# A change to a kernel

A Trainium2 kernel in raw Bass. Each change is traced through the code before it is run; then its result is given, and at the end why.

## The inputs

From the reference program:

~~~python
D_MODEL = 2048
BATCH = 1
SEQ = 256
DEPTH = 1
SSM_EXPAND = 2
SSM_D_INNER = SSM_EXPAND * D_MODEL
SSM_HEAD_DIM = 64
SSM_HEADS = SSM_D_INNER // SSM_HEAD_DIM
SSM_GROUPS = 8
SSM_HEADS_PER_GROUP = SSM_HEADS // SSM_GROUPS
SSM_STATE = 128
SSM_CONV = 4
SSM_CHUNK = 256
SSM_CONV_CH = SSM_D_INNER + 2 * SSM_GROUPS * SSM_STATE
ATT_HEAD_DIM = 64
ATT_HEADS = D_MODEL // (2 * ATT_HEAD_DIM)
ATT_QK = 2 * ATT_HEADS * ATT_HEAD_DIM
ATT_V = ATT_HEADS * 2 * ATT_HEAD_DIM
Q_BLOCK = 128
ROPE_THETA = 10000.0
FFN_HIDDEN = (((8 * D_MODEL + 2) // 3 + 255) // 256) * 256
IN_SIZES = (SSM_D_INNER, SSM_CONV_CH, SSM_HEADS, ATT_QK, ATT_QK, ATT_V, D_MODEL, D_MODEL)
IN_TOTAL = sum(IN_SIZES)
NORM_EPS = 1e-6
SUBLN_EPS = 1e-5
kernel_name = "hybrid_gated_ssd_diffattn_swiglu"
_drawn_inputs = setup_inputs
def setup_inputs(seed: int = 0) -> dict:
    key = jax.random.key(seed)
    ks = jax.random.split(key, 24)
    f32 = jnp.float32
    L = DEPTH
    def normal(k, shape, scale):
        return jax.random.normal(k, shape, f32) * scale
    dt0 = jnp.exp(jax.random.uniform(ks[5], (L, SSM_HEADS), f32, math.log(1e-3), math.log(1e-1)))
    return {
        'x': normal(ks[0], (BATCH, SEQ, D_MODEL), 1.0),
        'mix_norm_w': 1.0 + normal(ks[1], (L, D_MODEL), 0.02),
        'w_in': normal(ks[2], (L, D_MODEL, IN_TOTAL), D_MODEL ** -0.5),
        'conv_w': normal(ks[3], (L, SSM_CONV, SSM_CONV_CH), SSM_CONV ** -0.5),
        'conv_b': normal(ks[4], (L, SSM_CONV_CH), 0.02),
        'dt_bias': dt0 + jnp.log(-jnp.expm1(-dt0)),
        'a_log': jnp.log(jax.random.uniform(ks[6], (L, SSM_HEADS), f32, 1.0, 16.0)),
        'd_skip': 1.0 + normal(ks[7], (L, SSM_HEADS), 0.02),
        'ssm_norm_w': 1.0 + normal(ks[8], (L, SSM_D_INNER), 0.02),
        'w_ssm_proj': normal(ks[9], (L, SSM_D_INNER, D_MODEL), SSM_D_INNER ** -0.5),
        'q_norm_w': 1.0 + normal(ks[10], (L, ATT_HEAD_DIM), 0.02),
        'k_norm_w': 1.0 + normal(ks[11], (L, ATT_HEAD_DIM), 0.02),
        'lambda_q1': normal(ks[12], (L, ATT_HEAD_DIM), 0.1),
        'lambda_k1': normal(ks[13], (L, ATT_HEAD_DIM), 0.1),
        'lambda_q2': normal(ks[14], (L, ATT_HEAD_DIM), 0.1),
        'lambda_k2': normal(ks[15], (L, ATT_HEAD_DIM), 0.1),
        'subln_w': 1.0 + normal(ks[16], (L, 2 * ATT_HEAD_DIM), 0.02),
        'w_attn_proj': normal(ks[17], (L, ATT_V, D_MODEL), ATT_V ** -0.5),
        'w_out': normal(ks[18], (L, D_MODEL, D_MODEL), D_MODEL ** -0.5),
        'ffn_norm_w': 1.0 + normal(ks[19], (L, D_MODEL), 0.02),
        'w_ffn_gate': normal(ks[20], (L, D_MODEL, FFN_HIDDEN), D_MODEL ** -0.5),
        'w_ffn_up': normal(ks[21], (L, D_MODEL, FFN_HIDDEN), D_MODEL ** -0.5),
        'w_ffn_down': normal(ks[22], (L, FFN_HIDDEN, D_MODEL), FFN_HIDDEN ** -0.5),
    }
def setup_inputs(seed=0):
    import zlib
    import numpy as np
    out = dict(_drawn_inputs(seed))
    spreads = {}
    factors = {'conv_b': 4.219,
     'd_skip': 8.0,
     'ssm_norm_w': 5.824,
     'q_norm_w': 6.723,
     'k_norm_w': 7.165,
     'lambda_q2': 8.0,
     'subln_w': 7.018,
     'ffn_norm_w': 4.587}
    for name, (base, spread) in spreads.items():
        noise = np.random.default_rng([zlib.crc32(name.encode()), seed]).standard_normal(out[name].shape)
        drawn = base * np.exp(spread * noise) if base else spread * noise
        out[name] = __import__('jax').numpy.asarray(drawn.astype(out[name].dtype))
    for name, factor in factors.items():
        out[name] = (out[name] * factor).astype(out[name].dtype)
    return out
~~~

## The kernel

This version passes the check below. Parts that the changes do not touch are left out, as marked.

~~~python
from contextlib import ExitStack, contextmanager
import concourse.bass as bass
import numpy as np
from concourse import mybir
F32 = mybir.dt.float32
F32R = mybir.dt.float32r
BF16 = mybir.dt.bfloat16
ALU = mybir.AluOpType
ACT = mybir.ActivationFunctionType
AX = mybir.AxisListType.X
P = 128
T = 256
TT = T // P
D = 2048
KD = D // P
DI = 2 * D
KI = DI // P
HS = 64
HP = 64
G = 8
HG = HS // G
NS = 128
TAPS = 4
XBC = DI + 2 * G * NS
NA = 16
DH = 64
STARTED = 2
FF = 5632
KF = FF // P
CW = 512
CT = CW // P
UK = 2
RING = 4
LEAD = 4
UPC = KD // UK
WARM_START, WARM_TILE, WARM_UNIT = 8, 4, 3
H_STEPS = ((4, 5), (6,), (7,), (), (), (), (), ())
H_UNITS = ((2, 3), (4, 5), (6,), (7,), (), (), (), ())
X_PIECES = ((0, 1), (1, 2), (2, 4), (4, 6), (6, 8))
SETS = KD // (2 * UK)
SEVEN = 2
RAWS = 4 * SETS
PRODUCTS = ("P1", "P2", "P3", "P5", "P7", "P6", "P4")
FIRST7 = 4 * SEVEN
AFTER7 = FIRST7 + len(PRODUCTS)
OPERANDS = RAWS + len(PRODUCTS) - 4
RAW_SLOT = (0, 3, 2, 0, 1, 2, 3)
S1, S2, S3, S4 = 0, 1, 2, 3
COL_Z = 0
COL_X = DI
COL_BC = COL_X + DI
COL_DT = COL_X + XBC
COL_Q = COL_DT + HS
COL_K = COL_Q + D
COL_V = COL_K + D
COL_GS = COL_V + D
COL_GA = COL_GS + D
NORM_EPS = 1e-6
SUBLN_EPS = 1e-5
LAM_INIT = 0.8 - 0.6 * float(np.exp(-0.3 * 0))
MASKED = -1e30
MAX, SUM, INVERSE, RATIO, SQUARES, SCRATCH, RSTD, ATT_COLUMNS = 0, 4, 8, 12, 14, 16, 18, 32
C_ID, C_TRI, C_MASK_SL, C_MASK_QK, C_ROPE = 0, P, 2 * P, 3 * P, 4 * P
C_ALL = C_ROPE + TT * 2 * DH
R_CONV = 2 * (XBC // P)
R_MIX, R_BIAS = 0, KD
R_FFN, R_SSM = R_BIAS + XBC // P, R_BIAS + XBC // P + KD
R_SUB = R_SSM + KI
R_ALL = R_SUB + 1
# ... lines 70 to 72 left out
    row, col = np.arange(P)[:, None], np.arange(P)[None, :]
# ... lines 74 to 82 left out
        at = C_ROPE + t * 2 * DH
# ... lines 84 to 86 left out
    def __init__(self):
        self.base, self.n, self.slot = 0, 0, 0
    def step(self, k=1):
        self.n += k
        self.slot += k
        return self.base + self.n
    def now(self, k=0):
        return self.base + self.n + k
@contextmanager
def repeat(engine, times, counts):
    before = [t.n for t, _ in counts]
    with engine.Fori(0, times) as i:
        for (t, per), n in zip(counts, before):
            t.base, t.n = i * per + n, 0
        yield i
        for t, per in counts:
            assert t.n == per, (t.n, per)
    for (t, per), n in zip(counts, before):
        t.base, t.n = 0, n + times * per
def layer(nc, x, mix_norm_w, w_in, conv_w, conv_b, dt_bias, a_log, d_skip, ssm_norm_w, w_ssm_proj,
# ... lines 107 to 109 left out
    with ctx:
        base = -(-nc.sbuf_base // 64) * 64
        def at(name, kb, shape, dtype=F32):
            return nc.alloc_sbuf_tensor_at(name, shape, dtype, offset=base + int(kb * 1024))
        def sem(name):
            return ctx.enter_context(nc.semaphore(name))
        w_raw = at("w_raw", 0, [P, RING, UK, CW])
        w_hi = at("w_hi", 16, [P, RING, UK, CW], F32R)
        w_lo = at("w_lo", 32, [P, RING, UK, CW], F32R)
        h_hi = at("h_hi", 48, [P, KD, T], F32R)
        h_lo = at("h_lo", 64, [P, KD, T], F32R)
        x2T_hi = at("x2T_hi", 48, [P, KD, T], F32R)
        x2T_lo = at("x2T_lo", 64, [P, KD, T], F32R)
# ... lines 123 to 136 left out
        (x_ss, x_scratch, x_rstd, y_ss, y_scratch, y_scale, x2_sums, x2_scratch, x2_scale, lam_dots, lam_parts) = (
            small[:, TT * n:TT * (n + 1)] for n in range(11))
# ... lines 139 to 174 left out
        after = at("after", 201, [P, P])
# ... lines 176 to 190 left out
        x2 = at("x2", 183, [P, TT, D])
        a_hi = at("a_hi", 87, [P, KF, T], F32R)
        a_lo = at("a_lo", 131, [P, KF, T], F32R)
        gate_f = at("gate_f", 175, [P, TT, CW])
        up_f = at("up_f", 179, [P, TT, CW])
        x2_sq = at("x2_sq", 87, [P, TT, D])
        s_hi = at("s_hi", 199, [P, 4, UK, P], F32R)
        s_lo = at("s_lo", 203, [P, 4, UK, P], F32R)
        h_sum = at("h_sum", 175, [P, 2 * UK, T])
        s_sum = at("s_sum", 179, [P, 4, UK, P])
        out_row = at("out_row", 175, [P, 2, TT, CW])
        acs_dram = nc.dram_tensor("acs_scratch", (HS, T), F32, kind="Internal").ap()
        acc = [ctx.enter_context(nc.psum_tensor(f"acc{p}", [P, 2, CW], F32)) for p in range(2)]
        side = ctx.enter_context(nc.psum_tensor("side", [P, 4, CW], F32))
        raw_in = [sem(f"raw_in{r}") for r in range(RING)]
        hi_ready = sem("hi_ready")
        lo_ready = sem("lo_ready")
        mm_done = sem("mm_done")
        acc_free = [sem(f"acc_free{p}") for p in range(2)]
# ... lines 210 to 213 left out
        dve_step, pool_step = sem("dve_step"), sem("pool_step")
# ... lines 215 to 240 left out
        y_hi_ready, y_lo_ready, y_added = sem("y_hi_ready"), sem("y_lo_ready"), sem("y_added")
        m_ready, m_T, m_hi_ready, m_lo_ready = sem("m_ready"), sem("m_T"), sem("m_hi_ready"), sem("m_lo_ready")
        x2_in, x2_ready, x2_T, x2_hi_ready, x2_lo_ready = (sem(n) for n in (
            "x2_in", "x2_ready", "x2_T", "x2_hi_ready", "x2_lo_ready"))
        x2_ss, x2_rstd = sem("x2_ss"), sem("x2_rstd")
        s_summed, s_hi_ready, s_lo_ready = sem("s_summed"), sem("s_hi_ready"), sem("s_lo_ready")
        weights_summed, p1_ready, mids_free, gates_summed = (sem(n) for n in ("weights_summed", "p1_ready", "mids_free", "gates_summed"))
        gate_f_ready, a_ready, a_T, a_hi_ready, a_lo_ready = (sem(n) for n in (
            "gate_f_ready", "a_ready", "a_T", "a_hi_ready", "a_lo_ready"))
        early_rows, out_done_act = sem("early_rows"), sem("out_done_act")
        out_ready, out_done = sem("out_ready"), [sem(f"out_done{p}") for p in range(2)]
        block = ctx.enter_context(nc.Block())
        conv_rows = conv_w[0].rearrange("j (m p) -> (j m) p", p=P)
        @block.sync
        def _(sp):
            unit = Tally()
            def load(source, row_tile, col):
                r = unit.slot % RING
                if not (unit.n < RING and isinstance(unit.base, int)):
                    sp.wait_ge(lo_ready, unit.now(1 - RING))
                src = source[0, row_tile * P:(row_tile + UK) * P, bass.ds(col, CW)]
                sp.dma_start(w_raw[:, r], src.rearrange("(k p) n -> p k n", p=P)).then_inc(raw_in[r], 16)
                unit.step()
            def chunk(source, col, units=UPC):
                for u in range(units):
                    load(source, u * UK, col)
# ... lines 267 to 326 left out
            with repeat(sp, FF // CW, [(unit, OPERANDS)]) as i:
                for s in range(SETS):
# ... lines 329 to 333 left out
                    else:
                        for source, row in ((w_ffn_gate, first), (w_ffn_gate, second), (w_ffn_up, first), (w_ffn_up, second)):
                            load(source, row, i * CW)
            def store(c):
                for t in range(TT):
                    sp.wait_ge(out_ready, TT * c + t + 1)
                    sp.dma_start(out[0, t * P:(t + 1) * P, c * CW:(c + 1) * CW], out_row[:, c % 2, t]).then_inc(out_done[c % 2], 16)
            for c in range(D // CW):
                for u in range(KF // UK):
                    load(w_ffn_down, u * UK, c * CW)
                    if c and u == KF // UK // 2:
                        store(c - 1)
            c = D // CW - 1
            sp.wait_ge(out_ready, TT * c + 1)
            sp.dma_start(out[0, 0:P, c * CW:(c + 1) * CW], out_row[:, c % 2, 0]).then_inc(out_done[c % 2], 16)
            sp.wait_ge(out_ready, TT * c + 3)
            sp.dma_start(out[0, P:T, c * CW + CW // 2:(c + 1) * CW], out_row[:, c % 2, 1, CW // 2:CW]).then_inc(out_done[c % 2], 16)
            for p in range(2):
                sp.wait_ge(out_done[p], 16 * TT * D // CW // 2)
        @block.scalar
        def _(act):
# ... lines 355 to 363 left out
            def split_hi(extra=0, held=RING):
                s, r = unit.n - extra, unit.slot % RING
                act.wait_ge(raw_in[r], unit.base * (16 // RING) + 16 * (s // RING + 1))
                if not (isinstance(unit.base, int) and s < RING):
                    act.wait_ge(mm_done, unit.now(1 - held))
                nc.scalar.activation(w_hi[:, r], w_raw[:, r], ACT.Copy).then_inc(hi_ready, 1)
                unit.step()
            def chunk_done():
                act.wait_ge(mm_done, unit.now(-LEAD))
            def sums(p):
                return acc[p][:].rearrange("p b (n t) -> p (b n) t", t=T)
# ... lines 375 to 429 left out
            def side_columns():
                return side[:, 2:4].rearrange("p b (n t) -> p (b n) t", t=T)
            def conv_first_taps(source, tile, buf, n):
                return nc.scalar.activation(buf, source, ACT.Identity, bias=cols[:, bass.ds(tile + (R_BIAS + n), 1)],
                                            scale=taps[:, TAPS - 1, bass.ds(tile + n, 1)])
# ... lines 435 to 608 left out
            def product_hi(i):
                act.wait_ge(a_T, i + 1)
                nc.scalar.activation(a_hi[:, bass.ds(i * CT, CT)], side[:, 0:2].rearrange("p b (n t) -> p (b n) t", t=T),
                                     ACT.Copy).then_inc(a_hi_ready, 1)
            def operand_hi(i, at):
                if at == OPERANDS:
                    unit.slot = 0
                if FIRST7 <= at < AFTER7:
                    n = at - FIRST7
                    source = RAW_SLOT[n]
                    if n < 3:
                        act.wait_ge(raw_in[source], raw.now(RAWS // 2) * (16 // RING) + 16)
                    else:
                        act.wait_ge(weights_summed, i * 4 + (n - 2))
                else:
                    nth = at if at < FIRST7 else at - (OPERANDS - RAWS)
                    source = nth % RING
                    act.wait_ge(raw_in[source], raw.now(nth - source) * (16 // RING) + 16)
                held = RING if at < OPERANDS else (3, 3, 3, 7)[at - OPERANDS]
                act.wait_ge(mm_done, unit.now(1 - held))
                nc.scalar.activation(w_hi[:, unit.slot % RING], w_raw[:, source], ACT.Copy).then_inc(hi_ready, 1)
                unit.step()
            def ffn_pair(i, head):
                for at in range(OPERANDS):
                    operand_hi(i, at + LEAD)
                    if head and at == 1:
                        act.wait_ge(s_summed, 1)
                        nc.scalar.activation(s_hi[:], s_sum[:], ACT.Copy).then_inc(s_hi_ready, 1)
                    if head and at == 2:
                        residual_hi(3)
                    if head and at in (3, 4):
                        t = at - 3
                        nc.scalar.activation(x2_sq[:, t], x2[:, t], ACT.Square, accum_out=x2_sums[:, t:t + 1]).then_inc(x2_ss, 1)
                    if not head and at == 3:
                        product_hi(i - 1)
                    if at == FIRST7 + 1:
                        act.wait_ge(mm_done, unit.now(-LEAD - 1))
                        if not head:
                            act.wait_ge(a_ready, i)
                        nc.scalar.activation(gate_f[:, 0], side[:, 2], ACT.Copy).then_inc(p1_ready, 1)
                    if at == AFTER7 + 1:
                        if head:
                            act.wait_ge(x2_rstd, 1)
                        act.wait_ge(gates_summed, i + 1)
                        nc.scalar.activation(gate_f[:, 0], gate_f[:, 0], ACT.Silu, scale=x2_scale[:, 0:1])
                        nc.scalar.activation(up_f[:, 1], up_f[:, 1], ACT.Silu, scale=x2_scale[:, 1:2]).then_inc(gate_f_ready, 1)
                raw.step(RAWS)
            raw = Tally()
            raw.n = unit.n - LEAD
            ffn_pair(0, True)
            with repeat(act, FF // CW - 1, [(unit, OPERANDS), (raw, RAWS)]) as i:
                ffn_pair(i + 1, False)
            for n in range(4 * (KF // UK) - LEAD):
                split_hi(unit.n - LEAD - n - raw.n)
                if n == 2:
                    product_hi(FF // CW - 1)
            c = D // CW - 1
            act.wait_ge(out_ready, TT * c + 2)
            nc.scalar.dma_start(out[0, P:T, c * CW:c * CW + CW // 2], out_row[:, c % 2, 1, 0:CW // 2]).then_inc(out_done_act, 16)
            act.wait_ge(out_done_act, 16)
        @block.vector
        def _(dve):
            unit, own = Tally(), Tally()
            def link(instruction):
                instruction.then_inc(dve_step, 1)
                dve.wait_ge(dve_step, own.step())
            def split_lo():
                r = unit.slot % RING
                dve.wait_ge(hi_ready, unit.now(1))
                nc.vector.tensor_tensor(w_lo[:, r], w_raw[:, r], w_hi[:, r].bitcast(F32), ALU.subtract).then_inc(lo_ready, 1)
                unit.step()
            def chunk_done():
                dve.wait_ge(mm_done, unit.now(-LEAD))
            def sums(p):
                return acc[p][:].rearrange("p b (n t) -> p (b n) t", t=T)
            nc.vector.memset(ones[:], 1.0).then_inc(ones_ready, 1)
# ... lines 685 to 727 left out
            def per_head(tile):
                return tile.rearrange("p t (h d) -> p t h d", d=DH)
# ... lines 730 to 771 left out
            def side_columns():
                return side[:, 2:4].rearrange("p b (n t) -> p (b n) t", t=T)
# ... lines 774 to 1035 left out
            def product_lo(i):
                dve.wait_ge(a_hi_ready, i + 1)
                cut = bass.ds(i * CT, CT)
                nc.vector.tensor_tensor(a_lo[:, cut], side[:, 0:2].rearrange("p b (n t) -> p (b n) t", t=T),
                                        a_hi[:, cut].bitcast(F32), ALU.subtract).then_inc(a_lo_ready, 1)
# ... lines 1041 to 1060 left out
            def weights_sum(at, one, other):
                return nc.vector.tensor_tensor(w_raw[:, at], w_raw[:, one], w_raw[:, other], ALU.add).then_inc(weights_summed, 1)
            def ffn_pair(i, head):
                for at in range(OPERANDS):
                    operand_lo(at + LEAD)
                    if head and at == 0:
                        stationary_sums()
                    if head and at == 2:
                        dve.wait_ge(s_hi_ready, 1)
                        nc.vector.tensor_tensor(s_lo[:], s_sum[:], s_hi[:].bitcast(F32), ALU.subtract).then_inc(s_lo_ready, 1)
                    if head and at == 3:
                        residual_lo(D // CW - 1)
                    if not head and at == 3:
                        product_lo(i - 1)
                    if at == FIRST7 - LEAD:
                        dve.wait_ge(raw_in[1], raw.now(RAWS // 2) * (16 // RING) + 16)
                        weights_sum(0, 0, 1)
                    if at == FIRST7 - LEAD + 2:
                        weights_sum(1, 1, 2)
                        dve.wait_ge(weights_summed, i * 4 + 2)
                        weights_sum(2, 0, 2)
                    if at == FIRST7 - LEAD + 3:
                        dve.wait_ge(weights_summed, i * 4 + 3)
                        weights_sum(3, 2, 3)
                    if at == AFTER7 - 2:
                        dve.wait_ge(mm_done, unit.now(-LEAD))
                        dve.wait_ge(p1_ready, i + 1)
                        if not head:
                            dve.wait_ge(a_T, i)
                        link(nc.vector.tensor_tensor(up_f[:, 0], side[:, 1], gate_f[:, 0], ALU.subtract))
                        link(nc.vector.tensor_tensor(up_f[:, 1], up_f[:, 0], side[:, 3], ALU.subtract))
                    if at == AFTER7 - 1:
                        nc.vector.tensor_tensor(up_f[:, 0], side[:, 0], up_f[:, 0], ALU.add)
                        nc.vector.tensor_tensor(gate_f[:, 1], side[:, 0], up_f[:, 1], ALU.add).then_inc(mids_free, 1)
                    if at == AFTER7:
                        dve.wait_ge(mm_done, unit.now(1 - LEAD))
                        nc.vector.tensor_tensor(gate_f[:, 0], acc[0][:, 0], gate_f[:, 0], ALU.add)
                        nc.vector.tensor_tensor(up_f[:, 1], acc[0][:, 1], up_f[:, 1], ALU.subtract).then_inc(gates_summed, 1)
                        dve.wait_ge(gates_summed, i + 1)
                        nc.vector.sem_inc(acc_free[0], 1)
                    if at == OPERANDS - 2:
                        dve.wait_ge(mm_done, unit.now(1 - LEAD))
                        dve.wait_ge(mids_free, i + 1)
                        nc.vector.tensor_tensor(up_f[:, 0], acc[1][:, 0], up_f[:, 0], ALU.add)
                        link(nc.vector.tensor_tensor(gate_f[:, 1], acc[1][:, 1], gate_f[:, 1], ALU.add))
                        nc.vector.sem_inc(acc_free[1], 1)
                if head:
                    dve.wait_ge(x2_rstd, 1)
                dve.wait_ge(gate_f_ready, i + 1)
                nc.vector.scalar_tensor_tensor(out=up_f[:, 0], in0=up_f[:, 0], scalar=x2_scale[:, 0:1], in1=gate_f[:, 0],
                                               op0=ALU.mult, op1=ALU.mult)
                nc.vector.scalar_tensor_tensor(out=up_f[:, 1], in0=gate_f[:, 1], scalar=x2_scale[:, 1:2], in1=up_f[:, 1],
                                               op0=ALU.mult, op1=ALU.mult).then_inc(a_ready, 1)
                raw.step(RAWS)
            raw = Tally()
            raw.n = unit.n - LEAD
            ffn_pair(0, True)
            with repeat(dve, FF // CW - 1, [(unit, OPERANDS), (raw, RAWS), (own, 3)]) as i:
                ffn_pair(i + 1, False)
            for c in range(D // CW):
                final = c == D // CW - 1
                for u in range(KF // UK - (LEAD if final else 0)):
                    split_lo()
                    if c == 0 and u == 3:
                        product_lo(FF // CW - 1)
                if final:
                    dve.wait_ge(out_done[c % 2], 16 * TT)
                    dve.wait_ge(early_rows, 1)
                    for first, last in ((0, 0), (0, CW // 2), (CW // 2, CW)):
                        t = 1 if last else 0
                        if last == CW // 2:
                            dve.wait_ge(mm_done, unit.now(0))
                        part = slice(first, last if t else CW)
                        nc.vector.tensor_tensor(out_row[:, c % 2, t, part], acc[c % 2][:, t, part],
                                                x2[:, t, c * CW + first:c * CW + (last if t else CW)], ALU.add).then_inc(out_ready, 1)
                    continue
                dve.wait_ge(mm_done, unit.now(-LEAD))
                if c >= 2:
                    dve.wait_ge(out_done[c % 2], 16 * TT)
                cut = slice(c * CW, (c + 1) * CW)
                for t in range(TT):
                    nc.vector.tensor_tensor(out_row[:, c % 2, t], acc[c % 2][:, t], x2[:, t, cut], ALU.add).then_inc(out_ready, 1)
                dve.wait_ge(out_ready, TT * (c + 1))
                nc.vector.sem_inc(acc_free[c % 2], 1)
        @block.gpsimd
        def _(pool):
            own = Tally()
            def rsqrt(out, mean_of, sums_at, tmp, eps):
                n = sums_at.shape[1]
                nc.gpsimd.tensor_tensor(tmp, sums_at, constant[1 / mean_of][:, 0:n], ALU.mult).then_inc(pool_step, 1)
                pool.wait_ge(pool_step, own.step())
                nc.gpsimd.tensor_tensor(tmp, tmp, constant[eps][:, 0:n], ALU.add).then_inc(pool_step, 1)
                pool.wait_ge(pool_step, own.step())
                return nc.gpsimd.tensor_tensor(out, tmp, power[:, 0:n], ALU.pow)
            pool.wait_ge(ones_ready, 1)
            nc.gpsimd.affine_select(ident, ones[:], [[-1, P]], ALU.is_equal, 0.0, base=0, channel_multiplier=1).then_inc(ident_ready, 1)
            constant = {}
            for n, value in enumerate((1 / D, 1 / DH, 1 / (2 * DH), 1 / CW, NORM_EPS, SUBLN_EPS)):
                constant[value] = pool_constants[:, n]
                nc.gpsimd.memset(constant[value], value)
            nc.gpsimd.memset(power, -0.5).then_inc(pool_step, 1)
            pool.wait_ge(pool_step, own.step())
            for t in range(TT):
# ... lines 1164 to 1179 left out
            def tail(g):
                pool.wait_ge(y_squared, g + 1)
                rsqrt(y_scale, CW, y_ss, y_scratch, SUBLN_EPS).then_inc(y_rstd, 1)
# ... lines 1183 to 1186 left out
            def group(g):
# ... lines 1188 to 1198 left out
                last.then_inc(skip_ready, 1)
            pool.wait_ge(const_in, 16)
            pool.wait_ge(acs_ready, 2)
            pool.dma_start(acs_dram[:], acsT[:]).then_inc(acs_out, 16)
            pool.wait_ge(acs_out, 16)
            loads(0)
            group(0)
            with repeat(pool, G - 1, [(own, 2)]) as i:
                pool.wait_ge(decay_exp, i * 2 + 2)
                loads(i + 1)
                tail(i)
                group(i + 1)
            tail(G - 1)
            pool.wait_ge(x2_ss, TT)
            rsqrt(x2_scale, D, x2_sums, x2_scratch, NORM_EPS).then_inc(x2_rstd, 1)
        @block.tensor
        def _(pe):
            unit, pair = Tally(), Tally()
            def rows_unit(p, k0, stat_hi, stat_lo, first, last):
                r = unit.slot % RING
                pe.wait_ge(lo_ready, unit.step())
                for kk in range(UK):
                    for t in range(TT):
                        cut = slice(t * P, (t + 1) * P)
                        for n, (a, w) in enumerate(((stat_hi, w_hi), (stat_hi, w_lo), (stat_lo, w_hi))):
                            done = nc.tensor.matmul(acc[p][:, t], a[:, k0 + kk, cut], w[:, r, kk], start=first and kk == n == 0,
                                                    stop=last and kk == UK - 1 and n == 2)
                done.then_inc(mm_done, 1)
            def chunk(p, hi, lo, units=UPC, between=None):
                pe.wait_ge(acc_free[p], pair.now(1))
                for u in range(units):
                    rows_unit(p, u * UK, hi, lo, u == 0, u == units - 1)
                    if between is not None:
                        between(u)
                if p:
                    pair.step()
            def transpose(out_at, in_):
                return nc.tensor.transpose(out_at, in_, ident)
            def keep_warm(times):
                for _ in range(times):
                    nc.tensor.matmul(acc[1][:, 0, 0:P], ones[:], ones[:], start=True, stop=True)
# ... lines 1240 to 1273 left out
            def vectors_between(u):
                if u == 4:
                    vector_columns()
# ... lines 1277 to 1410 left out
            def tail_between(g):
                def between(u):
                    if u in (2, 3):
                        y_products(g, u - 2)
                return between
# ... lines 1416 to 1453 left out
            def last_columns(u):
                if u == 0:
                    y_columns(G - 1)
# ... lines 1457 to 1465 left out
            def ssm_between(c):
                def between(u):
                    if c and u == 3:
                        merged_columns(c - 1)
                return between
# ... lines 1471 to 1490 left out
            for c in range(D // CW):
                chunk(c % 2, m_hi, m_lo, between=out_between(c))
            def products_columns(i):
                pe.wait_ge(a_ready, i + 1)
                pe.wait_ge(mids_free, i + 1)
                for n in range(CT):
                    for t in range(TT):
                        at_col = (n % 2) * T + t * P
                        last = transpose(side[:, n // 2, at_col:at_col + P], up_f[:, t, n * P:(n + 1) * P])
                last.then_inc(a_T, 1)
            def one_product(out_at, hi_of, lo_of, first, last):
                r = unit.slot % RING
                pe.wait_ge(lo_ready, unit.step())
                for kk in range(UK):
                    for n, (a, w) in enumerate(((hi_of(kk), w_hi), (hi_of(kk), w_lo), (lo_of(kk), w_hi))):
                        done = nc.tensor.matmul(out_at, a, w[:, r, kk], start=first and kk == n == 0, stop=last and kk == UK - 1 and n == 2)
                done.then_inc(mm_done, 1)
            def seven_products():
                k = 2 * UK * SEVEN
                def block(n, t):
                    cut = slice(t * P, (t + 1) * P)
                    return [lambda kk, x=x: x[:, k + n * UK + kk, cut] for x in (x2T_hi, x2T_lo)]
                def sums(n):
                    return [lambda kk, s=s: s[:, n, kk] for s in (s_hi, s_lo)]
                one_product(side[:, 2], *block(0, 0), True, True)
                one_product(acc[0][:, 0], *block(1, 0), False, False)
                one_product(acc[1][:, 0], *sums(S4), False, False)
                one_product(side[:, 0], *sums(S1), True, True)
                one_product(side[:, 3], *sums(S3), True, True)
                one_product(side[:, 1], *sums(S2), True, True)
                one_product(acc[0][:, 1], *block(1, 1), False, False)
            def ffn_pair(i, head):
                unit.slot = 0
                for s in range(SETS):
                    if s == SEVEN:
                        if head:
                            pe.wait_ge(s_lo_ready, 1)
                            pe.wait_ge(x2_lo_ready, 4)
                        else:
                            pe.wait_ge(a_lo_ready, i)
                        seven_products()
                        continue
                    for p in range(2):
                        if s == 0:
                            pe.wait_ge(acc_free[p], pair.now(1))
                        for n in range(2):
                            rows_unit(p, 2 * UK * s + UK * n, x2T_hi, x2T_lo, s == n == 0, s == SETS - 1 and n == 1)
                            if head and s == 0 and p == 0 and n == 1:
                                residual_columns(3)
                            if not head and s == 0 and p == 1 and n == 0:
                                products_columns(i - 1)
                pair.step()
            pe.wait_ge(x2_lo_ready, 3)
            ffn_pair(0, True)
            with repeat(pe, FF // CW - 1, [(unit, OPERANDS), (pair, 1)]) as i:
                ffn_pair(i + 1, False)
            unit.slot = 0
            def last_ffn(u):
                if u == 2:
                    products_columns(FF // CW - 1)
                if u == KF // UK - 3:
                    pe.wait_ge(a_lo_ready, FF // CW)
            def final_unit(p, k0, stat_hi, stat_lo):
                r = unit.slot % RING
                pe.wait_ge(lo_ready, unit.step())
                for t in range(TT):
                    cut = slice(t * P, (t + 1) * P)
                    for kk in range(UK):
                        for n, (a, w) in enumerate(((stat_hi, w_hi), (stat_hi, w_lo), (stat_lo, w_hi))):
                            done = nc.tensor.matmul(acc[p][:, t], a[:, k0 + kk, cut], w[:, r, kk], start=False, stop=kk == UK - 1 and n == 2)
                    if t == 0:
                        done.then_inc(early_rows, 1)
                done.then_inc(mm_done, 1)
            pe.wait_ge(a_lo_ready, FF // CW - 1)
            chunk(0, a_hi, a_lo, KF // UK, between=last_ffn)
            chunk(1, a_hi, a_lo, KF // UK)
            chunk(0, a_hi, a_lo, KF // UK)
            pe.wait_ge(acc_free[1], pair.now(1))
            for u in range(KF // UK - 1):
                rows_unit(1, u * UK, a_hi, a_lo, u == 0, False)
            final_unit(1, KF - UK, a_hi, a_lo)
            pair.step()
def kernel(**inputs):
    import concourse.bacc as bacc
    from concourse.bass_utils import run_bass_kernel_spmd
    nc = bacc.Bacc("TRN2", target_bir_lowering=False, num_devices=1)
    names = ("x", "mix_norm_w", "w_in", "conv_w", "conv_b", "dt_bias", "a_log", "d_skip", "ssm_norm_w", "w_ssm_proj",
             "q_norm_w", "k_norm_w", "lambda_q1", "lambda_k1", "lambda_q2", "lambda_k2", "subln_w", "w_attn_proj",
             "w_out", "ffn_norm_w", "w_ffn_gate", "w_ffn_up", "w_ffn_down")
    arrays = {f"in_{n}": np.ascontiguousarray(inputs[n]) for n in names}
    arrays["in_consts"] = constants()
    aps = [nc.dram_tensor(n, a.shape, F32, kind="ExternalInput").ap() for n, a in arrays.items()]
    out = nc.dram_tensor("out", (1, T, D), F32, kind="ExternalOutput").ap()
    layer(nc, *aps, out)
    result = run_bass_kernel_spmd(nc, [arrays], core_ids=[0])
    return result.results[0]["out"]
~~~

## The check

Each version is built for the chip and then run in the instruction-level simulator with its race detector on. The run must end, and the outputs must be finite and agree with the reference within bounds. A version can fail by a data race, a semaphore race, a deadlock, NaN or inf, wrong values, a read of memory that it has not written, or a refusal by the build. The simulator fills memory that was never written with NaN and refuses most reads of bytes that still belong to an earlier tile. The race detector takes semaphore waits and drains, with what follows from them, as order. Queue order serves between TensorE's matmuls and transposes, except in the row-tile case below; on another engine it does not order a compute instruction's write after an earlier compute instruction's read, whatever the distance. It also counts as data races, when nothing orders them, two engines on one PSUM bank and 32-partition quadrant, reads included; two matmuls from different row tiles of one tiling mode into one bank and quadrant; and two Pool instructions in which different Q7 cores both read or both write the same 16 partitions, the cores being counted from each operand's start partition. A wait on an engine's compute instruction covers its earlier compute instructions. Most reads of SBUF or PSUM bytes last written under another tensor's name are refused, padding included.

## Change 1, to the kernel above

~~~diff
--- before.py
+++ after.py
@@ -46,6 +46,13 @@
 OPERANDS = RAWS + len(PRODUCTS) - 4
 RAW_SLOT = (0, 3, 2, 0, 1, 2, 3)
 S1, S2, S3, S4 = 0, 1, 2, 3
+DOWN_SETS = KF // (2 * UK)
+DOWN_ORDER = ((0, 1, 3, 2, 5, 4, 7, 6, 8, 9, 10), (0, 2, 1, 4, 3, 6, 5, 8, 7, 9, 10))
+DOWN_SEVENS = ((2, 4, 6), (2, 4, 6, 8))
+DOWN = [(g, s, n) for g in range(2) for s in DOWN_ORDER[g] for n in range(len(PRODUCTS) if s in DOWN_SEVENS[g] else 4)]
+FIRST_DOWN = 4 * DOWN_SETS + 3 * len(DOWN_SEVENS[0])
+SEVENTH = [(g, s) for g in range(2) for s in DOWN_ORDER[g] if s in DOWN_SEVENS[g]]
+PLAIN_UNITS = UPC * (7 * D // CW + 2 * G) + 3 * UPC * D // CW
 COL_Z = 0
 COL_X = DI
 COL_BC = COL_X + DI
@@ -198,6 +205,14 @@
         s_lo = at("s_lo", 203, [P, 4, UK, P], F32R)
         h_sum = at("h_sum", 175, [P, 2 * UK, T])
         s_sum = at("s_sum", 179, [P, 4, UK, P])
+        down_s_hi = at("down_s_hi", 48, [P, 4, 4, UK, P], F32R)
+        down_s_lo = at("down_s_lo", 64, [P, 4, 4, UK, P], F32R)
+        down_h_sum = at("down_h_sum", 199, [P, 2 * UK, T])
+        down_s_sum = at("down_s_sum", 203, [P, 4, UK, P])
+        p1_row = at("p1_row", 199, [P, CW])
+        v_sum = at("v_sum", 201, [P, CW])
+        y_sums = at("y_sums", 203, [P, CW])
+        p5_sum = at("p5_sum", 205, [P, CW])
         out_row = at("out_row", 175, [P, 2, TT, CW])
         acs_dram = nc.dram_tensor("acs_scratch", (HS, T), F32, kind="Internal").ap()
         acc = [ctx.enter_context(nc.psum_tensor(f"acc{p}", [P, 2, CW], F32)) for p in range(2)]
@@ -244,7 +259,7 @@
             "x2_in", "x2_ready", "x2_T", "x2_hi_ready", "x2_lo_ready"))
         x2_ss, x2_rstd = sem("x2_ss"), sem("x2_rstd")
         s_summed, s_hi_ready, s_lo_ready = sem("s_summed"), sem("s_hi_ready"), sem("s_lo_ready")
-        weights_summed, p1_ready, mids_free, gates_summed = (sem(n) for n in ("weights_summed", "p1_ready", "mids_free", "gates_summed"))
+        third_summed, weights_summed, p1_ready, mids_free, gates_summed = (sem(n) for n in ("third_summed", "weights_summed", "p1_ready", "mids_free", "gates_summed"))
         gate_f_ready, a_ready, a_T, a_hi_ready, a_lo_ready = (sem(n) for n in (
             "gate_f_ready", "a_ready", "a_T", "a_hi_ready", "a_lo_ready"))
         early_rows, out_done_act = sem("early_rows"), sem("out_done_act")
@@ -338,11 +353,20 @@
                 for t in range(TT):
                     sp.wait_ge(out_ready, TT * c + t + 1)
                     sp.dma_start(out[0, t * P:(t + 1) * P, c * CW:(c + 1) * CW], out_row[:, c % 2, t]).then_inc(out_done[c % 2], 16)
-            for c in range(D // CW):
-                for u in range(KF // UK):
-                    load(w_ffn_down, u * UK, c * CW)
-                    if c and u == KF // UK // 2:
-                        store(c - 1)
+            for g in range(2):
+                for position, s in enumerate(DOWN_ORDER[g]):
+                    first, second = 2 * UK * s, 2 * UK * s + UK
+                    one, other = 2 * g * CW, 2 * g * CW + CW
+                    if s in DOWN_SEVENS[g]:
+                        for row, col in ((first, one), (first, other), (second, other), (second, one)):
+                            load(w_ffn_down, row, col)
+                        unit.n += OPERANDS - RAWS
+                    else:
+                        for row, col in ((first, one), (second, one), (first, other), (second, other)):
+                            load(w_ffn_down, row, col)
+                    if g and position in (3, 5):
+                        store((position - 3) // 2)
+            store(2)
             c = D // CW - 1
             sp.wait_ge(out_ready, TT * c + 1)
             sp.dma_start(out[0, 0:P, c * CW:(c + 1) * CW], out_row[:, c % 2, 0]).then_inc(out_done[c % 2], 16)
@@ -618,8 +642,10 @@
                     source = RAW_SLOT[n]
                     if n < 3:
                         act.wait_ge(raw_in[source], raw.now(RAWS // 2) * (16 // RING) + 16)
+                    elif n == 4:
+                        act.wait_ge(third_summed, i * 16 + 16)
                     else:
-                        act.wait_ge(weights_summed, i * 4 + (n - 2))
+                        act.wait_ge(weights_summed, i * 3 + (1, 0, 2, 3)[n - 3])
                 else:
                     nth = at if at < FIRST7 else at - (OPERANDS - RAWS)
                     source = nth % RING
@@ -658,10 +684,35 @@
             ffn_pair(0, True)
             with repeat(act, FF // CW - 1, [(unit, OPERANDS), (raw, RAWS)]) as i:
                 ffn_pair(i + 1, False)
-            for n in range(4 * (KF // UK) - LEAD):
-                split_hi(unit.n - LEAD - n - raw.n)
-                if n == 2:
+            def down_hi(n):
+                g, s, m = DOWN[n]
+                loads = 4 * (g * DOWN_SETS + DOWN_ORDER[g].index(s))
+                source = m
+                if s in DOWN_SEVENS[g]:
+                    nth = FF // CW + SEVENTH.index((g, s))
+                    source = RAW_SLOT[m]
+                    if m == 4:
+                        act.wait_ge(third_summed, 16 * nth + 16)
+                    if m in (3, 5, 6):
+                        act.wait_ge(weights_summed, 3 * nth + (1, 0, 2, 3)[m - 3])
+                act.wait_ge(raw_in[source], (raw.n + loads) * (16 // RING) + 16)
+                act.wait_ge(mm_done, unit.now(1 - RING))
+                nc.scalar.activation(w_hi[:, unit.slot % RING], w_raw[:, source], ACT.Copy).then_inc(hi_ready, 1)
+                unit.step()
+            def down_sums_hi(j):
+                act.wait_ge(s_summed, j + 2)
+                nc.scalar.activation(down_s_hi[:, j], down_s_sum[:], ACT.Copy).then_inc(s_hi_ready, 1)
+            for n in range(LEAD, len(DOWN)):
+                down_hi(n)
+                g, s, m = DOWN[n]
+                if n == 6:
                     product_hi(FF // CW - 1)
+                if (g, s, m) in ((0, 1, 1), (0, 3, 1), (0, 2, 1), (1, 0, 1)):
+                    down_sums_hi(((0, 1), (0, 3), (0, 2), (1, 0)).index((g, s)))
+                if s == DOWN_SEVENS[g][-1] and m == len(PRODUCTS) - 1:
+                    act.wait_ge(mm_done, unit.now(-LEAD))
+                    act.wait_ge(s_lo_ready, 4 + g)
+                    nc.scalar.activation(p1_row[:], side[:, 2], ACT.Copy).then_inc(p1_ready, 1)
             c = D // CW - 1
             act.wait_ge(out_ready, TT * c + 2)
             nc.scalar.dma_start(out[0, P:T, c * CW:c * CW + CW // 2], out_row[:, c % 2, 1, 0:CW // 2]).then_inc(out_done_act, 16)
@@ -1076,11 +1127,10 @@
                         dve.wait_ge(raw_in[1], raw.now(RAWS // 2) * (16 // RING) + 16)
                         weights_sum(0, 0, 1)
                     if at == FIRST7 - LEAD + 2:
-                        weights_sum(1, 1, 2)
-                        dve.wait_ge(weights_summed, i * 4 + 2)
+                        dve.wait_ge(third_summed, i * 16 + 16)
                         weights_sum(2, 0, 2)
                     if at == FIRST7 - LEAD + 3:
-                        dve.wait_ge(weights_summed, i * 4 + 3)
+                        dve.wait_ge(weights_summed, i * 3 + 2)
                         weights_sum(3, 2, 3)
                     if at == AFTER7 - 2:
                         dve.wait_ge(mm_done, unit.now(-LEAD))
@@ -1117,23 +1167,28 @@
             ffn_pair(0, True)
             with repeat(dve, FF // CW - 1, [(unit, OPERANDS), (raw, RAWS), (own, 3)]) as i:
                 ffn_pair(i + 1, False)
-            for c in range(D // CW):
-                final = c == D // CW - 1
-                for u in range(KF // UK - (LEAD if final else 0)):
-                    split_lo()
-                    if c == 0 and u == 3:
-                        product_lo(FF // CW - 1)
-                if final:
-                    dve.wait_ge(out_done[c % 2], 16 * TT)
-                    dve.wait_ge(early_rows, 1)
-                    for first, last in ((0, 0), (0, CW // 2), (CW // 2, CW)):
-                        t = 1 if last else 0
-                        if last == CW // 2:
-                            dve.wait_ge(mm_done, unit.now(0))
-                        part = slice(first, last if t else CW)
-                        nc.vector.tensor_tensor(out_row[:, c % 2, t, part], acc[c % 2][:, t, part],
-                                                x2[:, t, c * CW + first:c * CW + (last if t else CW)], ALU.add).then_inc(out_ready, 1)
-                    continue
+            def down_lo(n):
+                g, s, m = DOWN[n]
+                source = RAW_SLOT[m] if s in DOWN_SEVENS[g] else m
+                r = unit.slot % RING
+                dve.wait_ge(hi_ready, unit.now(1))
+                nc.vector.tensor_tensor(w_lo[:, r], w_raw[:, source], w_hi[:, r].bitcast(F32), ALU.subtract).then_inc(lo_ready, 1)
+                unit.step()
+            def down_sums(j):
+                s = DOWN_SEVENS[1][j]
+                dve.wait_ge(a_lo_ready, s + 1)
+                k = 2 * UK * s
+                link(nc.vector.tensor_tensor(down_h_sum[:], a_hi[:, k:k + 2 * UK].bitcast(F32), a_lo[:, k:k + 2 * UK].bitcast(F32), ALU.add))
+                a11, a21, a12, a22 = (down_h_sum[:, UK * n:UK * (n + 1), P * t:P * (t + 1)] for n in range(2) for t in range(TT))
+                nc.vector.tensor_tensor(down_s_sum[:, S3], a11, a21, ALU.subtract)
+                link(nc.vector.tensor_tensor(down_s_sum[:, S1], a21, a22, ALU.subtract))
+                link(nc.vector.tensor_tensor(down_s_sum[:, S2], a11, down_s_sum[:, S1], ALU.subtract))
+                nc.vector.tensor_tensor(down_s_sum[:, S4], a12, down_s_sum[:, S2], ALU.subtract).then_inc(s_summed, 1)
+            def down_sums_lo(j):
+                dve.wait_ge(s_hi_ready, j + 2)
+                nc.vector.tensor_tensor(down_s_lo[:, j], down_s_sum[:], down_s_hi[:, j].bitcast(F32), ALU.subtract).then_inc(s_lo_ready, 1)
+                dve.wait_ge(s_lo_ready, j + 2)
+            def out_rows(c):
                 dve.wait_ge(mm_done, unit.now(-LEAD))
                 if c >= 2:
                     dve.wait_ge(out_done[c % 2], 16 * TT)
@@ -1142,6 +1197,63 @@
                     nc.vector.tensor_tensor(out_row[:, c % 2, t], acc[c % 2][:, t], x2[:, t, cut], ALU.add).then_inc(out_ready, 1)
                 dve.wait_ge(out_ready, TT * (c + 1))
                 nc.vector.sem_inc(acc_free[c % 2], 1)
+            def combined(g, part):
+                one, other = (slice((2 * g + p) * CW, (2 * g + p + 1) * CW) for p in range(2))
+                if part == 0:
+                    dve.wait_ge(mm_done, unit.now(-LEAD))
+                    dve.wait_ge(p1_ready, FF // CW + g + 1)
+                    link(nc.vector.tensor_tensor(v_sum[:], side[:, 1], p1_row[:], ALU.subtract))
+                    link(nc.vector.tensor_tensor(y_sums[:], v_sum[:], side[:, 3], ALU.subtract))
+                if part == 1:
+                    nc.vector.tensor_tensor(v_sum[:], side[:, 0], v_sum[:], ALU.add)
+                    link(nc.vector.tensor_tensor(p5_sum[:], side[:, 0], y_sums[:], ALU.add))
+                    nc.vector.sem_inc(mids_free, 1)
+                if part == 2:
+                    nc.vector.tensor_tensor(x2[:, 0, one], x2[:, 0, one], p1_row[:], ALU.add)
+                    link(nc.vector.tensor_tensor(x2[:, 1, one], x2[:, 1, one], y_sums[:], ALU.subtract))
+                if part == 3:
+                    nc.vector.tensor_tensor(x2[:, 0, other], x2[:, 0, other], v_sum[:], ALU.add)
+                    link(nc.vector.tensor_tensor(x2[:, 1, other], x2[:, 1, other], p5_sum[:], ALU.add))
+            for n in range(LEAD, len(DOWN)):
+                down_lo(n)
+                g, s, m = DOWN[n]
+                nth = FF // CW + (SEVENTH.index((g, s)) if s in DOWN_SEVENS[g] else 0)
+                if s in DOWN_SEVENS[g] and m == 0:
+                    dve.wait_ge(raw_in[1], (raw.n + 4 * (g * DOWN_SETS + DOWN_ORDER[g].index(s))) * (16 // RING) + 16)
+                    weights_sum(0, 0, 1)
+                if s in DOWN_SEVENS[g] and m == 2:
+                    dve.wait_ge(third_summed, 16 * nth + 16)
+                    weights_sum(2, 0, 2)
+                if s in DOWN_SEVENS[g] and m == 3:
+                    dve.wait_ge(weights_summed, 3 * nth + 2)
+                    weights_sum(3, 2, 3)
+                if n == 7:
+                    product_lo(FF // CW - 1)
+                for j, (first, last) in enumerate((((0, 1, 0), (0, 1, 2)), ((0, 3, 0), (0, 3, 2)), ((0, 2, 0), (0, 2, 2)),
+                                                   ((1, 0, 0), (1, 0, 2)))):
+                    if (g, s, m) == first:
+                        down_sums(j)
+                    if (g, s, m) == last:
+                        down_sums_lo(j)
+                if s == (8, 7)[g]:
+                    combined(g, m)
+                if n - LEAD in (FIRST_DOWN - 3, FIRST_DOWN - 1):
+                    out_rows((n - LEAD - FIRST_DOWN + 3) // 2)
+            dve.wait_ge(mm_done, unit.now(-2))
+            cut = slice(2 * CW, 3 * CW)
+            dve.wait_ge(out_done[0], 16 * TT)
+            for t in range(TT):
+                nc.vector.tensor_tensor(out_row[:, 0, t], acc[0][:, t], x2[:, t, cut], ALU.add).then_inc(out_ready, 1)
+            c = D // CW - 1
+            dve.wait_ge(out_done[1], 16 * TT)
+            dve.wait_ge(early_rows, 1)
+            for first, last in ((0, 0), (0, CW // 2), (CW // 2, CW)):
+                t = 1 if last else 0
+                if last == CW // 2:
+                    dve.wait_ge(mm_done, unit.now(0))
+                part = slice(first, last if t else CW)
+                nc.vector.tensor_tensor(out_row[:, 1, t, part], acc[1][:, t, part],
+                                        x2[:, t, c * CW + first:c * CW + (last if t else CW)], ALU.add).then_inc(out_ready, 1)
         @block.gpsimd
         def _(pool):
             own = Tally()
@@ -1211,6 +1323,21 @@
             tail(G - 1)
             pool.wait_ge(x2_ss, TT)
             rsqrt(x2_scale, D, x2_sums, x2_scratch, NORM_EPS).then_inc(x2_rstd, 1)
+            def third_weights_sum(i):
+                pool.wait_ge(pool_step, own.now())
+                pool.wait_ge(weights_summed, i * 3 + 1)
+                pool.wait_ge(raw_in[2], i * (16 // RING * RAWS) + (16 // RING * (PLAIN_UNITS + RAWS // 2) + 16))
+                nc.gpsimd.tensor_tensor(y_scratch, y_ss, y_ss, ALU.mult).then_inc(pool_step, 1)
+                own.step()
+                pool.dma_start(w_raw[:, 1], w_raw[:, 2], accum_op=ALU.add).then_inc(third_summed, 16)
+            third_weights_sum(0)
+            with repeat(pool, FF // CW - 1, [(own, 1)]) as i:
+                third_weights_sum(i + 1)
+            raws = PLAIN_UNITS + RAWS * FF // CW
+            for nth, (g, s) in enumerate(SEVENTH):
+                pool.wait_ge(weights_summed, 3 * (FF // CW + nth) + 1)
+                pool.wait_ge(raw_in[2], (raws + 4 * (g * DOWN_SETS + DOWN_ORDER[g].index(s))) * (16 // RING) + 16)
+                pool.dma_start(w_raw[:, 1], w_raw[:, 2], accum_op=ALU.add).then_inc(third_summed, 16)
         @block.tensor
         def _(pe):
             unit, pair = Tally(), Tally()
@@ -1505,19 +1632,18 @@
                     for n, (a, w) in enumerate(((hi_of(kk), w_hi), (hi_of(kk), w_lo), (lo_of(kk), w_hi))):
                         done = nc.tensor.matmul(out_at, a, w[:, r, kk], start=first and kk == n == 0, stop=last and kk == UK - 1 and n == 2)
                 done.then_inc(mm_done, 1)
-            def seven_products():
-                k = 2 * UK * SEVEN
+            def seven_products(k, stationary, tables, first=True, last=True):
                 def block(n, t):
                     cut = slice(t * P, (t + 1) * P)
-                    return [lambda kk, x=x: x[:, k + n * UK + kk, cut] for x in (x2T_hi, x2T_lo)]
+                    return [lambda kk, x=x: x[:, k + n * UK + kk, cut] for x in stationary]
                 def sums(n):
-                    return [lambda kk, s=s: s[:, n, kk] for s in (s_hi, s_lo)]
-                one_product(side[:, 2], *block(0, 0), True, True)
+                    return [lambda kk, s=s: s[:, n, kk] for s in tables]
+                one_product(side[:, 2], *block(0, 0), first, last)
                 one_product(acc[0][:, 0], *block(1, 0), False, False)
                 one_product(acc[1][:, 0], *sums(S4), False, False)
-                one_product(side[:, 0], *sums(S1), True, True)
-                one_product(side[:, 3], *sums(S3), True, True)
-                one_product(side[:, 1], *sums(S2), True, True)
+                one_product(side[:, 0], *sums(S1), first, last)
+                one_product(side[:, 3], *sums(S3), first, last)
+                one_product(side[:, 1], *sums(S2), first, last)
                 one_product(acc[0][:, 1], *block(1, 1), False, False)
             def ffn_pair(i, head):
                 unit.slot = 0
@@ -1528,7 +1654,7 @@
                             pe.wait_ge(x2_lo_ready, 4)
                         else:
                             pe.wait_ge(a_lo_ready, i)
-                        seven_products()
+                        seven_products(2 * UK * SEVEN, (x2T_hi, x2T_lo), (s_hi, s_lo))
                         continue
                     for p in range(2):
                         if s == 0:
@@ -1545,11 +1671,6 @@
             with repeat(pe, FF // CW - 1, [(unit, OPERANDS), (pair, 1)]) as i:
                 ffn_pair(i + 1, False)
             unit.slot = 0
-            def last_ffn(u):
-                if u == 2:
-                    products_columns(FF // CW - 1)
-                if u == KF // UK - 3:
-                    pe.wait_ge(a_lo_ready, FF // CW)
             def final_unit(p, k0, stat_hi, stat_lo):
                 r = unit.slot % RING
                 pe.wait_ge(lo_ready, unit.step())
@@ -1562,14 +1683,30 @@
                         done.then_inc(early_rows, 1)
                 done.then_inc(mm_done, 1)
             pe.wait_ge(a_lo_ready, FF // CW - 1)
-            chunk(0, a_hi, a_lo, KF // UK, between=last_ffn)
-            chunk(1, a_hi, a_lo, KF // UK)
-            chunk(0, a_hi, a_lo, KF // UK)
-            pe.wait_ge(acc_free[1], pair.now(1))
-            for u in range(KF // UK - 1):
-                rows_unit(1, u * UK, a_hi, a_lo, u == 0, False)
-            final_unit(1, KF - UK, a_hi, a_lo)
-            pair.step()
+            for g in range(2):
+                for position, s in enumerate(DOWN_ORDER[g]):
+                    k = 2 * UK * s
+                    if s in DOWN_SEVENS[g]:
+                        first, last = s == DOWN_SEVENS[g][0], s == DOWN_SEVENS[g][-1]
+                        if first:
+                            pe.wait_ge(a_lo_ready, FF // CW)
+                            pe.wait_ge(mids_free, FF // CW + g)
+                        j = DOWN_SEVENS[1].index(s)
+                        pe.wait_ge(s_lo_ready, j + 2)
+                        seven_products(k, (a_hi, a_lo), (down_s_hi[:, j], down_s_lo[:, j]), first, last)
+                        continue
+                    for p in range(2):
+                        if position == 0:
+                            pe.wait_ge(acc_free[p], pair.now(1))
+                        for n in range(2):
+                            ends = position == DOWN_SETS - 1 and n == 1
+                            if g and p and ends:
+                                final_unit(1, k + UK, a_hi, a_lo)
+                            else:
+                                rows_unit(p, k + UK * n, a_hi, a_lo, position == n == 0, ends)
+                            if g == position == 0 and p and n == 0:
+                                products_columns(FF // CW - 1)
+                pair.step()
 def kernel(**inputs):
     import concourse.bacc as bacc
     from concourse.bass_utils import run_bass_kernel_spmd
~~~

### Trace

1. The diff, hunk by hunk.
 - Constants: `DOWN_ORDER`, `DOWN_SEVENS`, `DOWN`, `FIRST_DOWN`, `SEVENTH`, `PLAIN_UNITS`.
 - SBUF: `down_s_hi`/`down_s_lo` at 48 and 64 KiB; `down_h_sum`, `down_s_sum` at 199 and 203; `p1_row`, `v_sum`, `y_sums`, `p5_sum` at 199, 201, 203, 205.
 - Semaphore `third_summed`.
 - SP: down loads in set order, new store positions.
 - ACT: new thresholds in `operand_hi`; `down_hi`, `down_sums_hi`, `p1_row` copy.
 - DVE: `weights_sum(1, 1, 2)` removed; `down_lo`, `down_sums`, `down_sums_lo`, `combined`, new tail.
 - Pool: accumulating DMA of `w_raw[:, 2]` into `w_raw[:, 1]`.
 - PE: general `seven_products`, new down loop on `acc` and `side`.

2. Counts. KF=44, so `DOWN_SETS`=11. Group 0 has 8*4+3*7=53 operands, and `FIRST_DOWN`=44+9=53 agrees. Its indices are: set 0 at 0-3, set 1 at 4-7, set 3 at 8-11, set 2 at 12-18, set 5 at 19-22, set 4 at 23-29, set 7 at 30-33, set 6 at 34-40, set 8 at 41-44, set 9 at 45-48, set 10 at 49-52. `PLAIN_UNITS`=8*(28+16)+96=448; 56 chunks of 8 give 448, so the Pool thresholds are consistent.

3. Space. `down_s_hi` is 4*4*2*128*4=16384 bytes, 48 to 64 KiB, and `down_s_lo` runs 64 to 80. The small buffers end at 207 KiB, where `s_lo` ended already. No growth.

4. Are the products right? The raw slots hold b11, b12, b22, b21. The Pool DMA makes slot 1 b12+b22, and DVE makes slots 0, 2, 3 b11+b12, that plus b22, that plus b21. With S1=a21-a22 and S2=a11-a21+a22, P6-P1-P7 is -a21*b11+a22*(b11+b12+b22). P4 minus this is C21, and P5 plus this is C22. C12=P3+P5+P6-P1. `combined` adds with those signs to the right halves of `x2`. The `side` sums start only at the first seven of a group. Algebra holds.

5. Raw ring. The Pool DMA waits for `weights_summed` 3*nth+1 (the read of slot 1 done) and for `raw_in[2]`. DVE waits `third_summed` 16*nth+16 before overwriting slot 2, and ACT waits the same before m=4. A following load of slot 1 waits `lo_ready` N+5, which covers m=4. The DMA itself is ordered against its neighbours, and accumulation from GpSimd is the form that the Trainium skill's DMA page allows.

6. Does the write of a raw slot follow DVE's own read of it? `down_lo(12)` reads `w_raw[:, 0]` and increments `lo_ready`. Next come `dve.wait_ge(raw_in[1], ...)` and `weights_sum(0, 0, 1)`, which writes `w_raw[:, 0]`. The raw wait is on a DMA and says nothing about that subtraction; no `lo_ready` wait stands between. At m=2, `down_lo(14)` reads slot 2 and `weights_sum(2, 0, 2)` writes it behind only `third_summed`, whose DMA waited for `weights_summed` from m=0. By the check's rule, DVE queue order does not order a write after an earlier read. Both pairs are unordered. In the pairs before this, `operand_lo` is left out and may hold a wait, so nothing is claimed there.

7. Old regions under the new tables. At n=5 ACT writes `down_s_hi` over `x2T_hi`. `down_hi(5)` waited for mm_done N0+2, with N0 the total at the end of the ffn pairs, so every ffn matmul is done. DVE's `down_h_sum` at n=4 follows hi_ready, whose ACT instruction waited for N0+1. `down_s_lo` follows s_hi_ready. These close.

8. `down_sums`. j=0 is set 2, k=8, block 2, and `a_lo_ready` 3 covers it; j=3 needs 9. The `s_summed`, `s_hi_ready` and `s_lo_ready` values are 2,3,4,5. PE asks j+2. j=2 is ready at (0,2,2), ahead of set 6; j=3 at (1,0,2), ahead of set 8. No cycle. `p1_row` overwrites `down_h_sum` only after `s_lo_ready` 4 or 5.

9. Is `side` complete when `combined(0, 0)` reads it? The trigger is `s == 8` with m=0, n=41, directly after set 6. After `down_lo(41)`, `unit.n` is N0+42, so `dve.wait_ge(mm_done, unit.now(-LEAD))` asks for N0+38: indices 0 to 37 done. Set 6 is 34 P1, 35 P2, 36 P3, 37 P5, 38 P7, 39 P6, 40 P4. The next line reads `side[:, 1]`, which index 39 writes, and the one after reads `side[:, 3]`, which index 38 writes.

10. Could another wait cover index 39? `p1_ready` 12 comes from ACT after n=40, which waited mm_done N0+37 and s_lo_ready 4. hi_ready for n=41 carries mm_done N0+38. `link` waits on DVE itself only. Nothing reaches N0+40. The ffn version waits after `operand_lo(at + LEAD)` with at=AFTER7-2, where now(-LEAD) is at+1=AFTER7-1, P6 included; in the down loop n is not four ahead of its set, so the same expression comes out short.

11. How likely is the overlap? PE may start index 38 only after 37, so when DVE passes N0+38 PE may still be in P7, with P6's 6 matmuls into bank `side[:, 1]` still ahead, and lo_ready for 39 already given. The PSUM page says a TensorE write and a VectorE access in one bank and quadrant collide. Group 1 repeats this: set 7 follows set 8.

12. Other places. `out_rows` at n=54 asks N0+51, and acc0's last operand is index 50; at n=56 N0+53 covers acc1. `products_columns` comes before the first seven, which waits a_lo_ready 11. `mids_free` values 11 and 12 match. The p1 copy needs index 34, and N0+37 covers it.

13. Weighing. No hang, build fault or uninitialised read shows. Two printed faults are unordered accesses: the raw slot overwritten after `down_lo` from n=12, met first, and DVE reading `side[:, 1]` and `side[:, 3]` before P6 and P7 are finished at n=41. The second holds on any schedule, and could also spoil values, but the race detector should report first. The forecast is a data race.

Verdict before the run: it fails with a data race (chance of passing: 4 in 100).

### Result

The version failed with a data race.

~~~text
PsumBankConflict: PSUM bank conflict (core 0): DVE READ(side) and the earlier PE WRITE(side) both use PSUM bank 5, partitions 0-31, and nothing orders them: the earlier instruction is PE instruction #8675 and engine DVE is only synchronized with PE instructions through #8663.
Prior Instruction I-12023 :  PE Matmult out=[dt.float32@side_set+512:[[2048, 128], [1, 512]]] in=[dt.float32r@w_hi_50_set+3584:[[4096, 128], [1, 512]], dt.float32r@down_s_lo_130_set+2432:[[4096, 128], [1, 128]]] start_tensor_calc=False stop_tensor_calc=True tile_size=(128, 128) tile_position=(0, 0)  update:S[mm_done]++1
Current Instruction I-6433 : DVE TensorTensor wait:S[p1_ready]>=12 out=[dt.float32@v_sum_134_set:[[512, 128], [1, 512]]] in=[dt.float32@side_set+512:[[2048, 128], [1, 512]], dt.float32@p1_row_133_set:[[512, 128], [1, 512]]] op=AluOpType.subtract  update:S[dve_step]++1
~~~

## Trying a fix

Steps 9 and 10. Current reads `side[:, 1]`, bank 5, at `p1_ready` 12; prior is P6's last matmul, PE #8675, against covered #8663: twelve matmuls, two operands. `combined` needs `unit.now(-2)`, for both groups. Step 6's two raw-slot overwrites need `lo_ready` waits too.

~~~diff
--- before.py
+++ after.py
@@ -1201,5 +1201,5 @@
                 one, other = (slice((2 * g + p) * CW, (2 * g + p + 1) * CW) for p in range(2))
                 if part == 0:
-                    dve.wait_ge(mm_done, unit.now(-LEAD))
+                    dve.wait_ge(mm_done, unit.now(-2))
                     dve.wait_ge(p1_ready, FF // CW + g + 1)
                     link(nc.vector.tensor_tensor(v_sum[:], side[:, 1], p1_row[:], ALU.subtract))
@@ -1220,7 +1220,9 @@
                 nth = FF // CW + (SEVENTH.index((g, s)) if s in DOWN_SEVENS[g] else 0)
                 if s in DOWN_SEVENS[g] and m == 0:
+                    dve.wait_ge(lo_ready, unit.now())
                     dve.wait_ge(raw_in[1], (raw.n + 4 * (g * DOWN_SETS + DOWN_ORDER[g].index(s))) * (16 // RING) + 16)
                     weights_sum(0, 0, 1)
                 if s in DOWN_SEVENS[g] and m == 2:
+                    dve.wait_ge(lo_ready, unit.now())
                     dve.wait_ge(third_summed, 16 * nth + 16)
                     weights_sum(2, 0, 2)
~~~

At n=41 the wait becomes N0+40, so P7 and P6 are finished; PE already has the `lo_ready` counts for them, so no cycle arises. Group 1 has the same spacing. The `lo_ready` waits ask only for an increment already queued on DVE. No space or count changes. The later additions, stores and final rows recount correctly, but they had not been reached by the failed run, so a hidden fault remains possible. Chance of passing: 85 in 100.

The patched version passed the check.

The pass confirms the cure: with `unit.now(-2)` the first read of `side` follows P6 in both groups (not run on a chip). "need `lo_ready` waits too" is not borne out: the failing run went past n=12 and reported only the `side` pair, and no run has the `unit.now(-2)` wait without them, so nothing printed shows that the check asks for them. The new `mm_done` wait also holds DVE's next splits behind P6; calling `combined` two operands later would let `unit.now(-LEAD)` itself reach N0+40 (not run).

## Why change 1 failed

The deciding rule stands in the check and the Trainium skill's PSUM page: a TensorE write and a VectorE read in one bank and quadrant must be ordered. Before the change the down loop summed nothing in `side`; DVE read `acc` at a chunk's end, where `now(-LEAD)` covered that chunk; the last chunk waited for `early_rows` and `now(0)`. By that page a chip that overlaps the two raises `PSUM_COLLISION` and mostly reads wrong data; P6 could also be missing from the sum (not run).

The trace in hindsight. Steps 9 and 10 decided it, and their counts hold.

Step 13 is false in ranking the raw slot overwrite "met first": the simulator went past n=12 and reported the `side` pair. Step 6's claim, "Both pairs are unordered", led to that ranking. No printed wait orders them in the failing version, yet the checker raised nothing there. The patched version puts a `lo_ready` wait before each, which no run tested alone; why the checker was silent is not shown, and a chip is not settled.

The pass also showed no fault in the accumulating DMA, the product signs or the overlaid tables. Group 1's early read stood in the failing version and is gone in the patched version (not run separately).

To carry over. When a wait written as `unit.now(-LEAD)` is copied from a loop whose index trails the operand being split by LEAD into one whose index is that operand, recount which product index it covers, and check that against the last matmul writing each PSUM bank read next.
